# A change to a kernel

A Trainium2 kernel in raw Bass. Each change is traced through the code before it is run; then its result is given, and at the end why.

## The inputs

From the reference program:

~~~python
D_MODEL = 1024
BATCH = 1
SEQ = 1024
DEPTH = 1
D_MIX = D_MODEL
NSA_HEADS = 8
NSA_KV_HEADS = 2
NSA_HEAD_DIM = 64
NSA_WIDTH = NSA_HEADS * NSA_HEAD_DIM
NSA_KV_WIDTH = NSA_KV_HEADS * NSA_HEAD_DIM
CMP_LEN = 32
CMP_STRIDE = 16
CMP_HIDDEN = 2 * NSA_HEAD_DIM
SLC_BLOCK = 64
SLC_TOPN = 16
WINDOW = 512
Q_BLOCK = 128
HG_HEADS = 4
HG_KEY_DIM = 128
HG_VAL_DIM = 128
HG_WIDTH = HG_HEADS * HG_VAL_DIM
HG_CHUNK = 64
ROPE_THETA = 500000.0
ROT_DIM = NSA_HEAD_DIM // 4
D_FF = 4 * D_MODEL
EPS = 1e-6
NEG = -1e30
IN_SPLITS = (NSA_WIDTH, NSA_KV_WIDTH, NSA_KV_WIDTH, NSA_KV_WIDTH, NSA_KV_WIDTH,
             NSA_KV_WIDTH, NSA_KV_WIDTH, NSA_HEADS * 3,
             HG_HEADS * HG_KEY_DIM, HG_HEADS * HG_KEY_DIM, HG_WIDTH, HG_WIDTH)
D_IN = sum(IN_SPLITS)
kernel_name = 'hymba_nsa_hgrn2_block'
_drawn_inputs = setup_inputs
def setup_inputs(seed: int = 0) -> dict:
    key = jax.random.key(seed)
    ks = jax.random.split(key, 18)
    f32 = jnp.float32
    def w(k, shape, fan_in):
        return jax.random.normal(k, shape, f32) * fan_in ** -0.5
    def gain(k, shape):
        return 1.0 + 0.02 * jax.random.normal(k, shape, f32)
    L = DEPTH
    return {
        'x': jax.random.normal(ks[0], (BATCH, SEQ, D_MODEL), f32),
        'attn_norm': gain(ks[1], (L, D_MODEL)),
        'w_in': w(ks[2], (L, D_MODEL, D_IN), D_MODEL),
        'q_norm': gain(ks[3], (L, NSA_HEAD_DIM)),
        'k_norm': gain(ks[4], (L, NSA_HEAD_DIM)),
        'cmp_pe_k': 0.02 * jax.random.normal(ks[5], (L, CMP_LEN, NSA_HEAD_DIM), f32),
        'cmp_w1_k': w(ks[6], (L, CMP_LEN * NSA_HEAD_DIM, CMP_HIDDEN), CMP_LEN * NSA_HEAD_DIM),
        'cmp_w2_k': w(ks[7], (L, CMP_HIDDEN, NSA_HEAD_DIM), CMP_HIDDEN),
        'cmp_pe_v': 0.02 * jax.random.normal(ks[8], (L, CMP_LEN, NSA_HEAD_DIM), f32),
        'cmp_w1_v': w(ks[9], (L, CMP_LEN * NSA_HEAD_DIM, CMP_HIDDEN), CMP_LEN * NSA_HEAD_DIM),
        'cmp_w2_v': w(ks[10], (L, CMP_HIDDEN, NSA_HEAD_DIM), CMP_HIDDEN),
        'nsa_out_norm': gain(ks[11], (L, NSA_WIDTH)),
        'hgrn_lb': 0.5 * jax.random.normal(ks[12], (L + 1, HG_HEADS * HG_KEY_DIM), f32),
        'hgrn_out_norm': gain(ks[13], (L, HG_VAL_DIM)),
        'w_out': w(ks[14], (L, D_MIX, D_MODEL), D_MIX),
        'mlp_norm': gain(ks[15], (L, D_MODEL)),
        'w_mlp_in': w(ks[16], (L, D_MODEL, D_FF), D_MODEL),
        'w_mlp_out': w(ks[17], (L, D_FF, D_MODEL), D_FF),
    }
def setup_inputs(seed=0):
    import zlib
    import numpy as np
    out = dict(_drawn_inputs(seed))
    spreads = {}
    factors = {'attn_norm': 3.052,
     'q_norm': 7.249,
     'k_norm': 8.0,
     'cmp_pe_k': 47.903,
     'nsa_out_norm': 36.96,
     'hgrn_out_norm': 7.829,
     'mlp_norm': 11.148,
     'cmp_pe_v': 8.0}
    for name, (base, spread) in spreads.items():
        noise = np.random.default_rng([zlib.crc32(name.encode()), seed]).standard_normal(out[name].shape)
        drawn = base * np.exp(spread * noise) if base else spread * noise
        out[name] = __import__('jax').numpy.asarray(drawn.astype(out[name].dtype))
    for name, factor in factors.items():
        out[name] = (out[name] * factor).astype(out[name].dtype)
    return out
~~~

## The kernel

This version passes the check below. Parts that the changes do not touch are left out, as marked.

~~~python
import numpy as np
import concourse.bass as bass
from concourse import mybir
F32 = mybir.dt.float32
F32R = mybir.dt.float32r
BF16 = mybir.dt.bfloat16
I32 = mybir.dt.int32
ALU = mybir.AluOpType
ACT = mybir.ActivationFunctionType
AX = mybir.AxisListType.X
P = 128
S = 1024
D = 1024
NT = S // P
KC = D // P
NH, NG, DK = 8, 2, 64
HPG = NH // NG
CMP_LEN, CMP_STRIDE = 32, 16
NCMP = (S - CMP_LEN) // CMP_STRIDE + 1
NCP = NCMP + 1
WIN_T = 512 // P
HH = 4
FF = 4096
BW = 512
# ... lines 25 to 27 left out
NSAW = 1304
# ... lines 29 to 35 left out
def constants():
# ... lines 37 to 41 left out
    eye = np.eye(P, dtype=np.float32)
    masks = np.zeros((P, 3 * P), np.float32)
# ... lines 44 to 52 left out
    for n, b in enumerate(LEVELS):
        same = (i[:, None] // (2 * b)) == (i[None, :] // (2 * b))
        tree[:, n * P:(n + 1) * P] = same & (i[:, None] % (2 * b) < b) & (i[None, :] % (2 * b) >= b)
    tree[:, len(LEVELS) * P:] = np.eye(P)
    return {"c_rope": rope, "c_eye": eye, "c_masks": as_bf16(masks), "c_cmask": as_bf16(cmask),
            "c_valid": np.ascontiguousarray(valid), "c_tree": tree}
class Steps:
    def __init__(self, sem):
        self.sem, self.base, self.n = sem, 0, 0
    def mark(self, ins):
        self.n += 1
        return ins.then_inc(self.sem, 1)
# ... lines 65 to 68 left out
    def enter(self, trip, per):
        self.start, self.per = self.base + self.n, per
        self.base, self.n = trip * per + self.start, 0
    def leave(self, trips):
        assert self.n == self.per, (self.n, self.per)
        self.base, self.n = self.start + trips * self.per, 0
class Items:
    def __init__(self):
# ... lines 77 to 85 stand in the diff
        self.order = []
        out = {}
        for j in range(-1, len(self.items)):
            if j == -1:
                self._prep(0)
            elif j == PREP_AT:
                self._prep(1)
            if j >= 0:
                kind, hh, t, tiles = self.items[j]
                n = 4 if kind == "cmp" else len(tiles)
                self.of[j] = []
                for g0 in range(0, n, 4):
                    self.of[j].append(len(self.groups))
                    self.groups.append(dict(item=j, first=g0, n=min(4, n - g0)))
        use_a = use_v = use_pt = 0
        for m, g in enumerate(self.groups):
            if g["item"] is None:
                g["act"], g["dve"] = True, True
            else:
                g["act"] = m % 2 == 0 or g["n"] <= 1
                g["dve"] = not g["act"]
                g["pt"] = use_pt % PT_SLOTS
                g["ptn"] = use_pt
                use_pt += 1
            use_a += g["act"]
# ... lines 111 to 126 stand in the diff
    at = {"small": 197376}
    base = (nc.sbuf_base + 31) // 32 * 32
    def sb(name, shape, dt, offset=None):
        if offset is None:
            n = 2 if dt == BF16 else 4
            for k in shape[1:]:
                n *= k
            n = (n + 31) // 32 * 32
            offset = at["small"]
            at["small"] += n
        return nc.alloc_sbuf_tensor_at(name, list(shape), dt, offset=base + offset)
    HT_H = sb("hT_high", [P, KC, S], F32R, 0)
    HT_L = sb("hT_low", [P, KC, S], F32R, 32768)
    RING = 4
# ... lines 141 to 143 left out
    NSA_AT, FM_AT, HV_AT = 90112, 131840, 164608
    nsa = sb("nsa", [P, NT, NSAW], F32, NSA_AT)
# ... lines 146 to 152 left out
    rtmp = sb("rope_products", [P, 4, 14 * 8], F32, HV_AT + 9216)
    hsum, hrs_a, hrs_t, hrstd = (sb(n, [P, NT, 20], F32, HV_AT + 11264 + 640 * i)
                                 for i, n in enumerate(("h_sums", "h_rsqrt_a", "h_rsqrt_t", "h_rstd")))
    w1 = sb("cmp_w1", [P, 2, CMP_LEN, P], F32, HV_AT)
    kcab = sb("cmp_tokens", [P, 2, S], F32)
# ... lines 158 to 168 stand in the diff
    hK0 = sb("hgrn_k0", [P, BW], F32, 16384)
    hQ = sb("hgrn_qd", [P, 2, BW], F32, 24576)
    hK = sb("hgrn_kd", [P, 2, BW], F32, 28672)
    hD = sb("hgrn_diff", [P, 2, BW], F32, 32768)
    hE = sb("hgrn_exp", [P, 2, BW], F32, 36864)
# ... lines 174 to 184 left out
    h1_H = sb("hidden_high", [P, 4, S], F32R, NSA_AT)
    h1_L = sb("hidden_low", [P, 4, S], F32R, NSA_AT + 16384)
# ... lines 187 to 191 left out
    eye = sb("eye", [P, P], F32)
# ... lines 193 to 203 left out
    coef = sb("coef", [P, 2, NT, 2], F32, 63776)
    cmx = sb("cmp_max", [P, 3, NT], F32, 63904)
# ... lines 206 to 211 left out
    ps = nc.alloc_psum_tensor("ps", [P, 8, BW], F32)
# ... lines 213 to 255 left out
    t_full = sem("t_full")
    t_act = sem("t_bank_emptied_by_act")
    t_dve = sem("t_bank_emptied_by_dve")
    qk_done = sem("qk_done")
    max_done = sem("max_done")
    exp_done = sem("exp_done")
    csum_done = sem("csum_done")
    pv_done = sem("pv_done")
    o_free = sem("o_free")
    att_step = sem("att_step")
# ... lines 266 to 317 left out
    def split_chunk(eng, n, n4, j, width=BW, first=False):
# ... lines 319 to 325 left out
        eng.tensor_tensor(w_low[:, s, 0:width], w_raw[:, s, 0:width],
                          w_high[:, s, 0:width].bitcast(F32), ALU.subtract).then_inc(w_split, 1)
    def three_passes(out_ap, a_hl, b_hl, first, last):
        ins = None
# ... lines 330 to 370 left out
    def high_rows(act, r, t):
        for j in range(2):
            n = 2 * t + j
            act.wait_ge(rowsT_done, 16 * r + n + 1)
            nc.scalar.activation(hT_slice(HT_H, j, t), bank4(n % 4), ACT.Copy).then_inc(rows_high, 1)
    def low_rows(dve, r, t):
        for j in range(2):
            n = 2 * t + j
            dve.wait_ge(rows_high, 16 * r + n + 1)
            nc.vector.tensor_tensor(hT_slice(HT_L, j, t), bank4(n % 4), hT_slice(HT_H, j, t).bitcast(F32),
                                    ALU.subtract).then_inc(rows_low, 1)
# ... lines 382 to 387 left out
    def root_act(act, bufs, width):
        sums, _, log, root = bufs
# ... lines 390 to 392 left out
        act.activation(root, log, ACT.Exp, scale=-0.5).then_inc(root_ready, 1)
    def root_dve(dve, bufs, width):
# ... lines 395 to 397 left out
        vnorm.mark(dve.tensor_scalar(a, sums, 1.0 / width, EPS, ALU.mult, ALU.add))
        vnorm.mark(dve.tensor_tensor(t, r, r, ALU.mult))
        vnorm.wait(dve)
        vnorm.mark(dve.tensor_tensor(t, t, a, ALU.mult))
        vnorm.wait(dve)
        vnorm.mark(dve.tensor_scalar(t, t, -0.5, 1.5, ALU.mult, ALU.add))
        vnorm.wait(dve)
        vnorm.mark(dve.tensor_tensor(r, r, t, ALU.mult))
        vnorm.wait(dve)
    hid2 = nsa[:, 0, KC0:KC0 + 2 * P]
    hid_e = nsa[:, 1, KC0:KC0 + P].rearrange("p (g n) -> p g n", g=NG)[:, :, 0:NCMP]
    hid_ps = ps[:, 5:7, 0:NCMP]
    pre_x = [fm[:, n // 4, 2 * (n % 4):2 * (n % 4) + 2, :, :].rearrange("p c h t -> p (c h t)") for n in range(8)]
    pre_e = [kcab[:, i, :] for i in range(2)]
    it = Items()
    def key_stack(tensor, m):
# ... lines 414 to 426 stand in the diff
            old = [u for u in it.groups if u.get("ptn") == n][0]
            eng.wait_ge(pv_done, ib + (old["item"] + 1))
    def tree_halves(ap, b):
        v = ap.rearrange("p (n c) -> p n c", c=2 * b)
        return v[:, :, 0:b], v[:, :, b:2 * b]
    def per_head(ap):
        return ap.rearrange("p (h t) -> p h t", h=HH)
    ngain = nsa[:, 0, KC0:KC0 + BW]
    hgain = nsa[:, 0, KW0:KW0 + P]
    eg = [nsa[:, 1 + i, KC0:KC0 + BW] for i in range(2)]
    junk_mix = [nsa[:, 5 + i, KC0:KC0 + BW] for i in range(2)]
    osq = [nsa[:, 3 + i, KC0:KC0 + BW] for i in range(2)]
# ... lines 439 to 442 left out
    with nc.Block() as block:
        @block.sync
        def _(sp):
            for t in range(NT):
                sp.dma_start(x_in[:, t, :], x[0, t * P:(t + 1) * P, :]).then_inc(x_loaded[t], 16)
            for j in range(KC):
                load_chunk(sp, 0, j, w_in0[j * P:(j + 1) * P, 2 * BW:NSAW], TAIL, first=j < RING)
            for pair, col0 in enumerate((0, HQ0, HI0)):
                if pair == 2:
                    sp.wait_ge(prep_done, 1)
                    for kv, w in enumerate((cmp_w1_k, cmp_w1_v)):
                        for a in range(2):
                            sp.dma_start(w1[a * DK:(a + 1) * DK, kv, :, :], w[0].rearrange("(j d) h -> d j h", d=DK))\
                                .then_inc(c2_loaded, 16)
                with sp.Fori(0, 2) as i:
                    n = (i + (1 + 2 * pair)) * KC
                    for j in range(KC):
                        load_chunk(sp, n, j, w_in0[j * P:(j + 1) * P, bass.ds(i * BW + col0, BW)])
# ... lines 461 to 470 stand in the diff
                        sp.wait_ge(st_ready, NT + 1)
                        for t in range(NT):
                            sp.dma_start(x1[:, t, :], x[0, t * P:(t + 1) * P, :]).then_inc(x2_loaded, 16)
                    load_chunk(sp, W_OUT_AT, blk * KC + k, w_out[0, k * P:(k + 1) * P, blk * BW:(blk + 1) * BW])
            sp.wait_ge(rows_ready, 2 * NT)
            sp.dma_start(gain2[:], mlp_norm[0].partition_broadcast(P)).then_inc(g2_loaded, 16)
            with sp.Fori(0, NF) as i:
                for j in range(KC):
                    load_chunk(sp, i * 16 + MLP_AT, j, w_mlp_in[0, j * P:(j + 1) * P, bass.ds(i * BW, BW)])
                for j in range(KC):
                    half, fc = divmod(j, 4)
                    load_chunk(sp, i * 16 + MLP_AT, KC + j,
                               w_mlp_out[0, bass.ds(i * BW + fc * P, P), half * BW:(half + 1) * BW])
            for t in range(NT):
                sp.wait_ge(res_out, 16 * (NF + 1) - NT + t + 1)
                sp.dma_start(out[0, t * P:(t + 1) * P, :], x1[:, t, :]).then_inc(out_sent, 16)
            sp.wait_ge(out_sent, 16 * NT)
        @block.gpsimd
        def _(pool):
# ... lines 490 to 492 left out
            for j in range(KC):
                split_chunk(pool, 0, 0, j, TAIL, first=j < RING)
            for pair in range(3):
                with pool.Fori(0, 2) as i:
                    for j in range(KC):
                        split_chunk(pool, (i + (1 + 2 * pair)) * KC, (i + (1 + 2 * pair)) * 2, j)
# ... lines 499 to 501 left out
            for n in range(4):
                if n >= 2:
                    pool.wait_ge(t_full, 2 * (n - 1))
                col = (KS0, KW0)[n // 2] + (n % 2) * DK
                stage_head(n, n % 2, nsa[:, :, col:col + DK])
# ... lines 507 to 513 stand in the diff
            pool.memset(hone[:], 1.0).then_inc(fill_set, 1)
            pool.memset(hA[:], 0.0).then_inc(fill_set, 1)
            pool.memset(hQ[:, :, :], 0.0).then_inc(fill_set, 1)
            pool.memset(hK[:, :, :], 0.0).then_inc(fill_set, 1)
            pool.wait_ge(fill_set, 1)
            pool.memset(hone[:].rearrange("p (n t) -> p n t", t=P)[:, :, 0:1], 0.0).then_inc(fill_set, 1)
            for n in range(4):
                f2 = fm[:, 1, 2 * n:2 * n + 2, :, :].rearrange("p c h t -> p (c h t)")
                pool.tensor_scalar(hk[:, 2 * n:2 * n + 2, :].rearrange("p c x -> p (c x)"), f2, -1.0, 1.0,
                                   ALU.mult, ALU.add).then_inc(k_done, 1)
            pool.wait_ge(bc_done, 4)
            with pool.Fori(0, NT) as c:
                bc = fm[:, 1, bass.ds(c, 1), :, :].rearrange("p a h t -> p (a h t)")
                k_c = hk[:, bass.ds(c, 1), :].rearrange("p a x -> p (a x)")
                def keys(n):
# ... lines 529 to 536 left out
                    pool.tensor_tensor(tree_halves(hK[:, n % 2, :], LEVELS[n])[0], tree_halves(k_c, LEVELS[n])[0],
                                       tree_halves(hE[:, n % 2, :], LEVELS[n])[0], ALU.mult).then_inc(kk_ready, 1)
# ... lines 539 to 554 left out
                pool.tensor_tensor(hKd[:], k_c, hEe[:, 1, :], ALU.mult).then_inc(kd_ready, 1)
# ... lines 556 to 561 left out
        def _(act):
# ... lines 563 to 584 left out
            def evacuate(b, blk, dst):
# ... lines 586 to 589 left out
                act.activation(dst, ps[:, b, 0:dst.shape[-1]] if len(dst.shape) == 2 else
                               ps[:, b, :].rearrange("p (c t) -> p c t", t=P), ACT.Copy).then_inc(proj_out, 1)
# ... lines 592 to 596 left out
            for t in range(NT):
# ... lines 598 to 601 left out
                act.activation(sq[:, t % 2, :], nsa[:, t, 0:NHEADCOL * DK], ACT.Square).then_inc(sq_ready, 1)
            act.activation(gates[:, :, :], nsa[:, :, GT0:NSAW], ACT.Exp, scale=-1.0).then_inc(gates_exp, 1)
            act.wait_ge(sq_summed, NT)
            root_act(act, head_bufs, DK)
            with act.Fori(0, 2) as i:
                for b in range(8):
                    c, half = divmod(b, 2)
                    evacuate(b, i + 3, fm[:, bass.ds(i, 1), 4 * half:4 * half + 4, c, :].rearrange("p a c t -> p (a c) t"))
            act.wait_ge(smallT, 1)
            act.activation(peT[:, :, :].rearrange("p a j -> p (a j)"), ps[:, 0, 0:2 * CMP_LEN], ACT.Copy).then_inc(smallT_out, 1)
            act.activation(lb[:, 0:2, :].rearrange("p a h -> p (a h)"), ps[:, 0, 64:64 + 2 * HH], ACT.Copy).then_inc(smallT_out, 1)
            act.wait_ge(hid_step, 3)
            act.activation(lb[:, 2:4, :], lb[:, 2:4, :], ACT.Exp).then_inc(lb_exp, 1)
            for kv in range(2):
                act.wait_ge(hid_full, kv + 1)
                act.activation(hid_e, hid_ps, ACT.Exp, scale=-1.0).then_inc(hid_exp, 1)
                act.wait_ge(cmp_full, kv + 1)
                if kv == 0:
                    act.activation(kc_H[:, :, :].rearrange("p g n -> p (g n)"), ps[:, 0, 0:P], ACT.Copy).then_inc(cmp_high, 1)
            act.wait_ge(pool_set, 2)
            for a in range(2):
                act.activation(vc[a * DK:(a + 1) * DK, a, :, :].rearrange("p g d -> p (g d)"),
                               ps[a * DK:(a + 1) * DK, 7, 0:P], ACT.Copy).then_inc(cmp_high, 1)
            for n in range(8):
                if n >= 2:
                    act.wait_ge(pre_done, n - 1)
                else:
                    act.wait_ge(proj_out, 40)
                act.activation(pre_e[n % 2], pre_x[n], ACT.Exp, scale=-1.0).then_inc(pre_exp, 1)
            with act.Fori(0, 2) as i:
                for t in range(NT):
# ... lines 633 to 664 stand in the diff
                    for m in it.of[j]:
                        if it.groups[m]["act"]:
# ... lines 667 to 675 stand in the diff
            act.wait_ge(o_free, 72)
            for n in range(4):
                f2 = fm[:, 1, 2 * n:2 * n + 2, :, :].rearrange("p c h t -> p (c h t)")
                if n >= 2:
                    act.wait_ge(bc_done, n - 1)
                act.activation(hlf[:, n % 2, :], f2, ACT.Ln).then_inc(ln_done, 1)
            with act.Fori(0, NT) as c:
                bc = fm[:, 1, bass.ds(c, 1), :, :].rearrange("p a h t -> p (a h t)")
                for n, b in enumerate(LEVELS):
# ... lines 685 to 689 left out
                    act.activation(e2, d2, ACT.Exp).then_inc(e_half, 1)
                    act.activation(e1, d1, ACT.Exp, scale=-1.0).then_inc(e_ready, 1)
                act.wait_ge(st_ready, c + 1)
                act.activation(hEe[:, 0, :], bc, ACT.Exp).then_inc(eb_ready, 1)
                act.wait_ge(de_ready, c + 1)
                act.activation(hEe[:, 1, :], hDe[:], ACT.Exp).then_inc(ee_ready, 1)
                act.wait_ge(KT_full, c + 1)
                act.activation(hKT[:], ps[:, 3, :], ACT.Copy).then_inc(KT_ready, 1)
                act.wait_ge(st_full, c + 1)
                act.activation(hv[:, 0, bass.ds(c, 1), :].rearrange("p a x -> p (a x)"), ps[:, 2, :], ACT.Copy)\
# ... lines 700 to 702 left out
            for t in range(NT):
                if t >= 2:
                    act.wait_ge(ysum_ready, t - 1)
                act.activation(junk_mix[t % 2], nsa[:, t, 0:BW], ACT.Square, accum_out=ssq[:, t:t + 1]).then_inc(ysum_ready, 1)
# ... lines 707 to 711 left out
                act.activation(eg[t % 2], hv[:, 1, t, :], ACT.Exp, scale=-1.0).then_inc(eg_ready, 1)
# ... lines 713 to 728 left out
            with act.Fori(0, NF) as i:
                def high(b):
                    act.wait_ge(sqd, i * 8 + (b + 1))
                    c, half = divmod(b, 2)
                    act.activation(h1_H[:, c, half * BW:(half + 1) * BW], relu2[:, b % 4, :], ACT.Copy).then_inc(h_high, 1)
# ... lines 734 to 743 left out
        def _(dve):
            dve.wait_ge(c_loaded, 16 * NCONST)
            def rows(t):
                if t >= 2:
                    dve.wait_ge(rowsT_done, 2 * (t - 1))
                dve.scalar_tensor_tensor(row[:, t % 2, :], x_in[:, t, :], rstd[:, t:t + 1], gain_row[:],
                                         ALU.mult, ALU.mult).then_inc(rows_ready, 1)
# ... lines 751 to 757 left out
            for t in range(NT):
                dve.wait_ge(sq_ready, t + 1)
                dve.tensor_reduce(hsum[:, t, 0:NHEADCOL],
                                  sq[:, t % 2, :].rearrange("p (h d) -> p h d", d=DK), AX, ALU.add).then_inc(sq_summed, 1)
# ... lines 762 to 816 left out
            for kv in range(2):
# ... lines 818 to 836 left out
                dve.tensor_tensor(hid2.rearrange("p (g a n) -> p g a n", g=NG, a=2)[:, :, :, 0:NCMP],
                                  hid_ps.unsqueeze(2).to_broadcast([P, NG, 2, NCMP]),
                                  hid_e.unsqueeze(2).to_broadcast([P, NG, 2, NCMP]), ALU.mult).then_inc(hid_ready, 1)
                if kv == 0:
                    dve.wait_ge(cmp_high, 1)
                    dve.tensor_tensor(kc_L[:, :, :].rearrange("p g n -> p (g n)"), ps[:, 0, 0:P],
                                      kc_H[:, :, :].rearrange("p g n -> p (g n)").bitcast(F32), ALU.subtract).then_inc(cmp_low, 1)
            pr = Steps(pre_step)
            for n in range(8):
                e = pre_e[n % 2]
                dve.wait_ge(pre_exp, n + 1)
                pr.mark(dve.tensor_scalar(e, e, 1.0, None, ALU.add))
                pr.wait(dve)
                pr.mark(dve.reciprocal(e, e))
                pr.wait(dve)
                if n < 4:
                    dve.tensor_tensor(pre_x[n], pre_x[n], e, ALU.mult).then_inc(pre_done, 1)
                else:
                    for c in range(2):
                        x3 = pre_x[n][:, c * BW:(c + 1) * BW].rearrange("p (h t) -> p h t", t=P)
                        e3 = e[:, c * BW:(c + 1) * BW].rearrange("p (h t) -> p h t", t=P)
                        pr.mark(dve.tensor_tensor(x3, e3, lb[:, 1, :].unsqueeze(2).to_broadcast([P, HH, P]), ALU.mult))
                        pr.wait(dve)
                        ins = dve.tensor_tensor(x3, x3, lb[:, 0, :].unsqueeze(2).to_broadcast([P, HH, P]), ALU.add)
# ... lines 861 to 867 stand in the diff
                i = g * 2 + pr
                tb, ab, vb, ib = i * len(it.groups) + 8, i * it.n_act + 8, i * it.n_dve + 8, i * len(it.items)
                def prep(hh):
# ... lines 871 to 877 stand in the diff
                    if kind != "cmp":
                        sv = scores_view(j)
# ... lines 880 to 886 stand in the diff
                                      cmx[:, 0, :].unsqueeze(2).to_broadcast([P, NT, NCP]), ALU.subtract).then_inc(max_done, 1)
                def finalize(j):
# ... lines 889 to 895 stand in the diff
                        y = nsa[:, :, bass.ds(ycol, DK)]
                        at_.mark(dve.reciprocal(cmx[:, 2, :], cmx[:, 1, :]))
                        at_.wait(dve)
                        at_.mark(dve.tensor_tensor(cmx[:, 2, :], cmx[:, 2, :],
# ... lines 900 to 906 stand in the diff
                    c = coef[:, hh, t, :]
                    dve.wait_ge(exp_done, ib + (j + 1))
                    at_.mark(dve.reciprocal(c, rsums[:, hh, t, :]))
                    at_.wait(dve)
# ... lines 911 to 943 stand in the diff
                    at_.enter(g * 2 + pr, 2 * (3 + 3 * NT))
                    att_dve(g, pr)
            at_.leave(4)
            dve.wait_ge(fill_set, 5)
            dve.wait_ge(t_full, 8 + 4 * len(it.groups))
            dve.memset(hst[:], 0.0).then_inc(st_ready, 1)
            for n in range(4):
# ... lines 951 to 953 left out
                dve.tensor_tensor_scan(f2, hone[:], hlf[:, n % 2, :], 0.0, ALU.mult, ALU.add).then_inc(bc_done, 1)
# ... lines 955 to 957 left out
            with dve.Fori(0, NT) as c:
                sst.enter(c, HH - 1)
                q_c = fm[:, 0, bass.ds(c, 1), :, :].rearrange("p a h t -> p (a h t)")
                def merge(u):
# ... lines 962 to 965 left out
                    dve.copy_predicated(per_head(hA[:]), tree[:, u, :].unsqueeze(1).to_broadcast([P, HH, P]),
                                        per_head(ps[:, u % 2, :])).then_inc(A_merged, 1)
                dve.wait_ge(st_ready, c + 1)
                for n, b in enumerate(LEVELS):
# ... lines 970 to 972 left out
                    dve.tensor_tensor(tree_halves(hQ[:, n % 2, :], b)[1], tree_halves(q_c, b)[1],
                                      tree_halves(hE[:, n % 2, :], b)[1], ALU.mult).then_inc(q_ready, 1)
# ... lines 975 to 977 left out
                dve.tensor_tensor(hQe[:], q_c, hEe[:, 0, :], ALU.mult).then_inc(qe_ready, 1)
# ... lines 979 to 989 left out
            for t in range(NT):
# ... lines 991 to 1000 left out
                dve.tensor_tensor(gt, gt, eg[t % 2], ALU.mult).then_inc(mg_ready, 1)
# ... lines 1002 to 1004 left out
            for t in range(NT):
# ... lines 1006 to 1013 left out
                dve.tensor_tensor(row2[:, t % 2, BW:D], o, hv[:, 1, t, :], ALU.mult).then_inc(rows_ready, 1)
# ... lines 1015 to 1017 left out
            def add_banks(full, count, used, half):
                for t in range(NT):
# ... lines 1020 to 1024 left out
                    dve.tensor_tensor(xs, ps[:, t, :], xs, ALU.add).then_inc(res_out, 1)
# ... lines 1026 to 1029 left out
            for g in range(2):
                root_dve(dve, cols_of(48 + 4 * g, 52 + 4 * g), D)
                for t in range(4 * g, 4 * g + 4):
# ... lines 1033 to 1036 left out
                    dve.scalar_tensor_tensor(row2[:, t % 2, :], x1[:, t, :], rstd[:, 48 + t:49 + t], gain2[:],
                                             ALU.mult, ALU.mult).then_inc(rows_ready, 1)
# ... lines 1039 to 1041 left out
            with dve.Fori(0, NF) as i:
# ... lines 1043 to 1048 left out
                for b in range(8):
                    dve.wait_ge(m1_out, i * 8 + (b + 1))
                    dve.tensor_tensor(relu2[:, b % 4, :], relu[:, b % 4, :], relu[:, b % 4, :], ALU.mult).then_inc(sqd, 1)
# ... lines 1052 to 1057 left out
        def _(pe):
# ... lines 1059 to 1061 left out
            def compress_pe(pe):
# ... lines 1063 to 1066 left out
                nc.tensor.transpose(ps[:, 0, 64:64 + 2 * HH], lb_rows[:], eye[0:2 * HH, 0:2 * HH]).then_inc(smallT, 1)
# ... lines 1068 to 1116 left out
            for m in range(8):
# ... lines 1118 to 1120 left out
                if m >= 2:
                    pe.wait_ge(t_dve, m - 1)
                stack_half(pe, m, n % 2, half)
            pe.wait_ge(m_loaded, 32)
            def att_pe(g, pr):
                i = g * 2 + pr
                ab, vb, ib = i * it.n_act + 8, i * it.n_dve + 8, i * len(it.items)
                def bank_free(m):
                    if m < 2:
                        pe.wait_ge(t_act, ab)
                        pe.wait_ge(t_dve, vb)
                        return
                    u = it.groups[m - 2]
                    if u["act"]:
                        pe.wait_ge(t_act, ab + u["act_after"])
                    if u["dve"]:
                        pe.wait_ge(t_dve, vb + u["dve_after"])
                def prep(hh):
                    pe.wait_ge(stage_ready, i * 2 + (4 + hh + 1))
                    for half, m in enumerate(it.prep[hh]):
                        bank_free(m)
# ... lines 1142 to 1148 stand in the diff
                        for t in range(NT):
                            o = ps[:, s_, t * NCP:(t + 1) * NCP]
                            for k_ in (kc_H, kc_L):
                                ins = nc.tensor.matmul(o, QT[:, hh, t * P:(t + 1) * P],
                                                       k_[:, bass.ds(g, 1), :].rearrange("p a n -> p (a n)"),
                                                       start=False, stop=t == NT - 1 and k_ is kc_L, skip_group_check=True)
                        ins.then_inc(qk_done, 1)
                        return
                    br = int(kind == "win")
                    w = max(2, len(tiles)) * P
                    nb = 1 if w <= BW else 2
                    mask_at = {(nb - 1, len(tiles) * P // nb - P): 1}
                    if br and t >= WIN_T:
# ... lines 1162 to 1168 stand in the diff
                                                   k_[:, br, bass.ds(g, 1), tiles[0] * P + b * (w // nb):tiles[0] * P + (b + 1) * (w // nb)]
# ... lines 1170 to 1176 stand in the diff
                    pe.wait_ge(exp_done, ib + (j + 1))
                    for m in it.of[j]:
# ... lines 1179 to 1192 stand in the diff
                            pe.wait_ge(t_act, ab + u["act_after"])
                        else:
                            pe.wait_ge(t_dve, vb + u["dve_after"])
                        for q in range(u["n"]):
                            lhs = pT[:, u["pt"], q * P:(q + 1) * P]
# ... lines 1198 to 1220 stand in the diff
            with pe.Fori(0, NG) as g:
                with pe.Fori(0, 2) as pr:
                    att_pe(g, pr)
            pe.wait_ge(bc_done, 4)
            with pe.Fori(0, NT) as c:
                def product(u, lhs, rhs):
                    for h in range(HH):
                        ins = nc.tensor.matmul(ps[:, u % 2, h * P:(h + 1) * P], lhs(h), rhs(h), start=True, stop=True)
# ... lines 1229 to 1237 left out
                product(7, lambda h: hK0[:, h * P:(h + 1) * P],
                        lambda h: fm[:, 0, bass.ds(c, 1), h, :].rearrange("p a t -> p (a t)"))
                pe.wait_ge(kd_ready, c + 1)
                for h in range(HH):
                    ins = nc.tensor.transpose(ps[:, 3, h * P:(h + 1) * P], hKd[:, h * P:(h + 1) * P], eye[:])
# ... lines 1243 to 1266 left out
            with pe.Fori(0, NF) as i:
# ... lines 1268 to 1270 left out
                for j in range(KC):
                    half, fc = divmod(j, 4)
                    s_ = (KC + j) % RING
# ... lines 1274 to 1291 left out
def kernel(**inputs):
# ... lines 1293 to 1300 left out
    for name, a in data.items():
        arrays[f"in_{name}_dram"] = a
        args.append(nc.dram_tensor(f"in_{name}_dram", a.shape, _mybir.dt.from_np(a.dtype), kind="ExternalInput").ap())
# ... lines 1304 to 1307 left out
~~~

## The check

Each version is built for the chip and then run in the instruction-level simulator with its race detector on. The run must end, and the outputs must be finite and agree with the reference within bounds. A version can fail by a data race, a semaphore race, a deadlock, NaN or inf, wrong values, a read of memory that it has not written, or a refusal by the build. The simulator fills memory that was never written with NaN and refuses most reads of bytes that still belong to an earlier tile. The race detector takes semaphore waits and drains, with what follows from them, as order. Queue order serves between TensorE's matmuls and transposes, except in the row-tile case below; on another engine it does not order a compute instruction's write after an earlier compute instruction's read, whatever the distance. It also counts as data races, when nothing orders them, two engines on one PSUM bank and 32-partition quadrant, reads included; two matmuls from different row tiles of one tiling mode into one bank and quadrant; and two Pool instructions in which different Q7 cores both read or both write the same 16 partitions, the cores being counted from each operand's start partition. A wait on an engine's compute instruction covers its earlier compute instructions. Most reads of SBUF or PSUM bytes last written under another tensor's name are refused, padding included.

## Change 1, to the kernel above

~~~diff
--- before.py
+++ after.py
@@ -77,9 +77,10 @@
         self.items = []
         for hh in range(2):
             self.items.append(("cmp", hh, 0, []))
-            for t in range(NT):
-                self.items.append(("slc", hh, t, list(range(t + 1))))
-                self.items.append(("win", hh, t, list(range(max(0, t - WIN_T), t + 1))))
+            for k in range(NT // 2):
+                for t in (2 * k, 2 * k + 1):
+                    self.items.append(("slc", hh, t, list(range(t + 1))))
+                    self.items.append(("win", hh, t, list(range(max(0, t - WIN_T), t + 1))))
         self.per_head = len(self.items) // 2
         self.groups, self.of = [], {}
         self.prep = {}
@@ -111,16 +112,37 @@
             use_v += g["dve"]
             g["act_after"], g["dve_after"] = use_a, use_v
         self.n_act, self.n_dve, self.n_pt = use_a, use_v, use_pt
+        self.place()
         assert use_pt % PT_SLOTS == 0 and len(self.groups) % 2 == 0
-    def alloc(self, j):
-        kind, hh, t, _ = self.items[j]
-        return 9 * hh + (0 if kind == "cmp" else 1 + t)
+    def place(self):
+        last = [-1] * S_BANKS
+        self.banks, self.before = [], []
+        for j, (kind, _, _, tiles) in enumerate(self.items):
+            order = sorted(range(S_BANKS), key=lambda b: (self.output_near(last[b], j), last[b]))
+            mine = sorted(order[:1 if len(tiles) <= 4 else 2])
+            self.banks.append(mine)
+            self.before.append([last[b] for b in mine if last[b] >= 0])
+            for b in mine:
+                last[b] = j
+    def output_near(self, u, j):
+        near = u >= 0 and self.items[u][0] == "cmp" and j < u + AHEAD + 3
+        return near
+    def pair(self, j):
+        hh, k = divmod(j, self.per_head)
+        return NT * hh + (k - 1) // 2
+    def pair_end(self, n):
+        return (NT + 1) * (n // NT) + 2 + n % NT
     def _prep(self, hh):
         self.prep[hh] = [len(self.groups), len(self.groups) + 1]
         for half in range(2):
             self.groups.append(dict(item=None, hh=hh, half=half, n=4))
 PREP_AT = 9
-PT_SLOTS = 5
+PT_SLOTS = 10
+P_SLOTS = 4
+AHEAD = 3
+S_BANKS = 5
+T_BANK = 5
+O_BANK = 7
 def program(nc, x, attn_norm, w_in, q_norm, k_norm, cmp_pe_k, cmp_w1_k, cmp_w2_k, cmp_pe_v, cmp_w1_v,
             cmp_w2_v, nsa_out_norm, hgrn_lb, hgrn_out_norm, w_out, mlp_norm, w_mlp_in, w_mlp_out,
             c_rope, c_eye, c_masks, c_cmask, c_valid, c_tree, out):
@@ -158,11 +180,11 @@
     KS_H = sb("k_high", [P, 2, NG, S], F32R, 0)
     KS_L = sb("k_low", [P, 2, NG, S], F32R, 16384)
     QT = sb("q_stack", [P, 2, S], F32R, 32768)
-    probs = sb("probs", [P, 2, S], F32, 40960)
-    pT = sb("probs_T", [P, PT_SLOTS, BW], F32, 49152)
+    probs = sb("probs", [P, P_SLOTS, S], F32, 65536)
+    pT = sb("probs_T", [P, PT_SLOTS, BW], F32, 40960)
     masks = sb("masks", [P, 3 * P], BF16, 61440)
     cmask = sb("cmask", [P, NT * NCP], BF16, 62464)
-    cdiff = sb("cmp_diff", [P, BW], F32, 59392)
+    cdiff = sb("cmp_diff", [P, BW], F32, 81920)
     stage = sb("stage", [P, 2, NT, 2, DK], F32, 197376)
     hk = sb("hgrn_k", [P, NT, BW], F32, 0)
     hlf = sb("hgrn_logf", [P, 2, 2 * BW], F32, 16384)
@@ -414,13 +436,13 @@
         return tensor[:, m // 4, (m // 2) % 2, (m % 2) * BW:(m % 2 + 1) * BW]
     def stack_half(pe, m, slot, half):
         for q in range(4):
-            ins = nc.tensor.transpose(ps[:, 4 + m % 2, q * P:(q + 1) * P],
+            ins = nc.tensor.transpose(ps[:, T_BANK + m % 2, q * P:(q + 1) * P],
                                       stage[:, slot, 4 * half + q, :, :].rearrange("p a d -> p (a d)"), eye[:])
         ins.then_inc(t_full, 1)
     def scores_view(j):
         w = len(it.items[j][3]) * P
-        b = 2 * (j % 2)
-        return ps[:, b, 0:w] if w <= BW else ps[:, b:b + 2, 0:w // 2]
+        b = it.banks[j]
+        return ps[:, b[0], 0:w] if w <= BW else ps[:, b[0]:b[1] + 1:b[1] - b[0], 0:w // 2]
     def pt_free(eng, m, ib):
         n = it.groups[m]["ptn"] - PT_SLOTS
         if n >= 0:
@@ -461,10 +483,10 @@
             sp.wait_ge(w_used, 8 * len(blocks))
             sp.dma_start(masks[:], c_masks.bitcast(BF16)).then_inc(m_loaded, 16)
             sp.dma_start(cmask[:], c_cmask.bitcast(BF16)).then_inc(m_loaded, 16)
+            sp.wait_ge(o_free, 72)
             for blk in range(2):
                 for k in range(KC):
                     if blk == 0 and k == RING:
-                        sp.wait_ge(o_free, 72)
                         sp.dma_start(tree[:, :, :].rearrange("p n t -> p (n t)"), c_tree).then_inc(t_loaded, 16)
                         sp.dma_start(ngain, nsa_out_norm[0].partition_broadcast(P)).then_inc(g_loaded, 16)
                         sp.dma_start(hgain, hgrn_out_norm[0].partition_broadcast(P)).then_inc(g_loaded, 16)
@@ -507,7 +529,9 @@
             with pool.Fori(0, NG) as g:
                 with pool.Fori(0, 2) as pr:
                     for hh in range(2):
-                        pool.wait_ge(t_full, (g * 2 + pr) * len(it.groups) + (6 + 2 * hh))
+                        done = it.prep[hh][1] + 1
+                        per = -(-(2 * len(it.groups) + done + 2 - 2 * hh) // 3)
+                        pool.wait_ge(t_full, (g * 2 + pr) * per + (6 + 2 * hh))
                         stand_alone(pool)
                         stage_head(None, hh, nsa[:, :, bass.ds(g * 256 + pr * 128 + hh * DK, DK)])
             pool.wait_ge(o_free, 72)
@@ -633,32 +657,33 @@
                     evacuate(t, i + 5, hv[:, bass.ds(i, 1), t, :].rearrange("p a c -> p (a c)"))
             for m in range(8):
                 act.wait_ge(t_full, m + 1)
-                act.activation(key_stack(KS_H, m), ps[:, 4 + m % 2, :], ACT.Copy).then_inc(t_act, 1)
+                act.activation(key_stack(KS_H, m), ps[:, T_BANK + m % 2, :], ACT.Copy).then_inc(t_act, 1)
             def att_act(g, pr):
                 i = g * 2 + pr
                 tb, ab, ib = i * len(it.groups) + 8, i * it.n_act + 8, i * len(it.items)
                 def prep(hh):
                     for half, m in enumerate(it.prep[hh]):
                         act.wait_ge(t_full, tb + (m + 1))
-                        act.activation(QT[:, hh, half * BW:(half + 1) * BW], ps[:, 4 + m % 2, :], ACT.Copy).then_inc(t_act, 1)
+                        act.activation(QT[:, hh, half * BW:(half + 1) * BW], ps[:, T_BANK + m % 2, :], ACT.Copy).then_inc(t_act, 1)
                 def exponentials(j):
                     kind, hh, t, tiles = it.items[j]
                     act.wait_ge(max_done, ib + (j + 1))
-                    act.wait_ge(t_full, tb + (it.of[j - 2][-1] + 1 if j >= 2 else 0))
+                    act.wait_ge(t_full, tb + (it.of[j - P_SLOTS][-1] + 1 if j >= P_SLOTS else 0))
                     if kind == "cmp":
-                        act.activation(probs[:, j % 2, 0:BW], cdiff[:], ACT.Exp).then_inc(exp_done, 1)
+                        act.activation(probs[:, j % P_SLOTS, 0:BW], cdiff[:], ACT.Exp).then_inc(exp_done, 1)
                         return
-                    if j in (2, it.per_head + 2):
+                    if j in (P_SLOTS, it.per_head + P_SLOTS):
                         act.wait_ge(csum_done, i * 2 + (hh + 1))
                     sv = scores_view(j)
                     w = len(tiles) * P
-                    o = probs[:, j % 2, 0:w]
+                    o = probs[:, j % P_SLOTS, 0:w]
                     if len(sv.shape) == 3:
                         o = o.rearrange("p (a b) -> p a b", a=2)
                     act.activation(o, sv, ACT.Exp, bias=negmax[:, j:j + 1],
                                    accum_out=rsums[:, hh, t, int(kind == "win"):int(kind == "win") + 1]).then_inc(exp_done, 1)
                 prep(0)
                 exponentials(0)
+                exponentials(1)
                 for j in range(len(it.items)):
                     if j == PREP_AT:
                         prep(1)
@@ -667,9 +692,9 @@
                             act.wait_ge(t_full, tb + (m + 1))
                             pt_free(act, m, ib)
                             n = it.groups[m]["n"] * P
-                            act.activation(pT[:, it.groups[m]["pt"], 0:n], ps[:, 4 + m % 2, 0:n], ACT.Copy).then_inc(t_act, 1)
-                    if j + 1 < len(it.items):
-                        exponentials(j + 1)
+                            act.activation(pT[:, it.groups[m]["pt"], 0:n], ps[:, T_BANK + m % 2, 0:n], ACT.Copy).then_inc(t_act, 1)
+                    if j + 2 < len(it.items):
+                        exponentials(j + 2)
             with act.Fori(0, NG) as g:
                 with act.Fori(0, 2) as pr:
                     att_act(g, pr)
@@ -861,7 +886,7 @@
                         ins.then_inc(pre_done, 1) if c else pr.mark(ins)
             for m in range(8):
                 dve.wait_ge(t_act, m + 1)
-                dve.tensor_tensor(key_stack(KS_L, m), ps[:, 4 + m % 2, :], key_stack(KS_H, m).bitcast(F32),
+                dve.tensor_tensor(key_stack(KS_L, m), ps[:, T_BANK + m % 2, :], key_stack(KS_H, m).bitcast(F32),
                                   ALU.subtract).then_inc(t_dve, 1)
             at_ = Steps(att_step)
             def att_dve(g, pr):
@@ -871,7 +896,7 @@
                     for half, m in enumerate(it.prep[hh]):
                         dve.wait_ge(t_act, ab + it.groups[m]["act_after"])
                         q = QT[DK:P, hh, half * BW:(half + 1) * BW]
-                        dve.tensor_tensor(q, ps[DK:P, 4 + m % 2, :], q.bitcast(F32), ALU.subtract).then_inc(t_dve, 1)
+                        dve.tensor_tensor(q, ps[DK:P, T_BANK + m % 2, :], q.bitcast(F32), ALU.subtract).then_inc(t_dve, 1)
                 def maximum(j):
                     kind, hh, t, tiles = it.items[j]
                     dve.wait_ge(qk_done, ib + (j + 1))
@@ -880,7 +905,7 @@
                         dve.tensor_reduce(negmax[:, j:j + 1], sv, AX if len(sv.shape) == 2 else mybir.AxisListType.XY,
                                           ALU.max, negate=True).then_inc(max_done, 1)
                         return
-                    sv = ps[:, 2 * (j % 2), :].rearrange("p (t n) -> p t n", n=NCP)
+                    sv = ps[:, it.banks[j][0], :].rearrange("p (t n) -> p t n", n=NCP)
                     at_.mark(dve.tensor_reduce(cmx[:, 0, :], sv, AX, ALU.max))
                     at_.wait(dve)
                     dve.tensor_tensor(cdiff[:].rearrange("p (t n) -> p t n", n=NCP), sv,
@@ -889,7 +914,6 @@
                     kind, hh, t, tiles = it.items[j]
                     head3 = g * 12 + pr * 6 + 3 * hh
                     ycol = g * 256 + pr * 128 + hh * DK
-                    bank = 6 + it.alloc(j) % 2
                     if kind == "slc":
                         return
                     if kind == "cmp":
@@ -900,7 +924,7 @@
                                                    gates[:, :, bass.ds(head3, 1)].rearrange("p t a -> p (t a)"), ALU.mult))
                         at_.wait(dve)
                         dve.wait_ge(pv_done, ib + (j + 1))
-                        dve.tensor_tensor(y, ps[:, bank, :].rearrange("p (t d) -> p t d", d=DK),
+                        dve.tensor_tensor(y, ps[:, it.banks[j][0], :].rearrange("p (t d) -> p t d", d=DK),
                                           cmx[:, 2, :].unsqueeze(2).to_broadcast([P, NT, DK]), ALU.mult).then_inc(o_free, 1)
                         return
                     y = nsa[:, t, bass.ds(ycol, DK)]
@@ -911,33 +935,35 @@
                     at_.mark(dve.tensor_tensor(c, c, gates[:, t, bass.ds(head3 + 1, 2)], ALU.mult))
                     at_.wait(dve)
                     dve.wait_ge(pv_done, ib + (j + 1))
-                    dve.wait_ge(o_free, i * 18 + (hh * 9 + 1 + t))
-                    at_.mark(dve.scalar_tensor_tensor(y, ps[:, bank, 0:DK], coef[:, hh, t, 0:1], y, ALU.mult, ALU.add))
+                    dve.wait_ge(o_free, i * 18 + (hh * 9 + 1))
+                    o0 = it.pair(j) % 4 * 2 * DK
+                    at_.mark(dve.scalar_tensor_tensor(y, ps[:, O_BANK, o0:o0 + DK], coef[:, hh, t, 0:1], y, ALU.mult, ALU.add))
                     at_.wait(dve)
-                    dve.scalar_tensor_tensor(y, ps[:, bank, DK:2 * DK], coef[:, hh, t, 1:2], y, ALU.mult, ALU.add)\
+                    dve.scalar_tensor_tensor(y, ps[:, O_BANK, o0 + DK:o0 + 2 * DK], coef[:, hh, t, 1:2], y, ALU.mult, ALU.add)\
                         .then_inc(o_free, 1)
                 prep(0)
                 maximum(0)
+                maximum(1)
                 for j in range(len(it.items)):
                     if j == PREP_AT:
                         prep(1)
-                    if j + 1 < len(it.items):
-                        maximum(j + 1)
+                    if j + 2 < len(it.items):
+                        maximum(j + 2)
                     kind, hh, t, tiles = it.items[j]
                     if kind == "cmp":
                         dve.wait_ge(exp_done, ib + (j + 1))
-                        dve.tensor_reduce(cmx[:, 1, :], probs[:, j % 2, 0:BW].rearrange("p (t n) -> p t n", n=NCP),
+                        dve.tensor_reduce(cmx[:, 1, :], probs[:, j % P_SLOTS, 0:BW].rearrange("p (t n) -> p t n", n=NCP),
                                           AX, ALU.add).then_inc(csum_done, 1)
                     for m in it.of[j]:
                         if it.groups[m]["dve"]:
                             dve.wait_ge(t_full, tb + (m + 1))
                             pt_free(dve, m, ib)
                             n = it.groups[m]["n"] * P
-                            dve.tensor_copy(pT[:, it.groups[m]["pt"], 0:n], ps[:, 4 + m % 2, 0:n]).then_inc(t_dve, 1)
-                    if j:
-                        if it.items[j - 1][0] == "cmp":
-                            dve.wait_ge(csum_done, i * 2 + (it.items[j - 1][1] + 1))
-                        finalize(j - 1)
+                            dve.tensor_copy(pT[:, it.groups[m]["pt"], 0:n], ps[:, T_BANK + m % 2, 0:n]).then_inc(t_dve, 1)
+                    if j >= 2:
+                        if it.items[j - 2][0] == "cmp":
+                            dve.wait_ge(csum_done, i * 2 + (it.items[j - 2][1] + 1))
+                        finalize(j - 2)
                 finalize(len(it.items) - 1)
             with dve.Fori(0, NG) as g:
                 with dve.Fori(0, 2) as pr:
@@ -1142,7 +1168,13 @@
                         stack_half(pe, m, hh, half)
                 def scores(j):
                     kind, hh, t, tiles = it.items[j]
-                    s_ = 2 * (j % 2)
+                    banks = it.banks[j]
+                    s_ = banks[0]
+                    for u in it.before[j]:
+                        if u > j - AHEAD:
+                            pe.wait_ge(exp_done, ib + (u + 1))
+                        if it.items[u][0] == "cmp":
+                            pe.wait_ge(o_free, i * 18 + (it.items[u][1] * 9 + 1))
                     if kind == "cmp":
                         pe.wait_ge(t_dve, vb + it.groups[it.prep[hh][1]]["dve_after"])
                         nc.tensor.matmul(ps[:, s_, :], masks[:, 0:P], cmask[:], start=True, stop=False, skip_group_check=True)
@@ -1162,7 +1194,7 @@
                         mask_at[(0, 0)] = 2
                     ms = [(b, c, k) for (b, c), k in mask_at.items()]
                     for b in range(nb):
-                        o = ps[:, s_ + b, 0:w // nb]
+                        o = ps[:, banks[b], 0:w // nb]
                         mine = [(c, k) for bb, c, k in ms if bb == b]
                         for n, k_ in enumerate((KS_H, KS_L)):
                             ins = nc.tensor.matmul(o, QT[:, hh, t * P:(t + 1) * P],
@@ -1170,7 +1202,7 @@
                                                    .rearrange("p a n -> p (a n)"),
                                                    start=n == 0, stop=n == 1 and not mine, skip_group_check=True)
                         for q, (c, k) in enumerate(mine):
-                            ins = nc.tensor.matmul(ps[:, s_ + b, c:c + P], masks[:, 0:P], masks[:, k * P:(k + 1) * P],
+                            ins = nc.tensor.matmul(ps[:, banks[b], c:c + P], masks[:, 0:P], masks[:, k * P:(k + 1) * P],
                                                    start=False, stop=q == len(mine) - 1, skip_group_check=True)
                     ins.then_inc(qk_done, 1)
                 def transposes(j):
@@ -1179,14 +1211,13 @@
                         bank_free(m)
                         u = it.groups[m]
                         for q in range(u["n"]):
-                            ins = nc.tensor.transpose(ps[:, 4 + m % 2, q * P:(q + 1) * P],
-                                                      probs[:, j % 2, (u["first"] + q) * P:(u["first"] + q + 1) * P], eye[:])
+                            ins = nc.tensor.transpose(ps[:, T_BANK + m % 2, q * P:(q + 1) * P],
+                                                      probs[:, j % P_SLOTS, (u["first"] + q) * P:(u["first"] + q + 1) * P], eye[:])
                         ins.then_inc(t_full, 1)
                 def outputs(j):
                     kind, hh, t, tiles = it.items[j]
-                    a = it.alloc(j)
-                    if kind != "win" and a >= 2:
-                        pe.wait_ge(o_free, i * 18 + (a - 1))
+                    if kind == "slc" and it.pair(j) >= 4:
+                        pe.wait_ge(o_free, i * 18 + it.pair_end(it.pair(j) - 4))
                     for m in it.of[j]:
                         u = it.groups[m]
                         if u["act"]:
@@ -1198,23 +1229,25 @@
                             if kind == "cmp":
                                 for half in range(2):
                                     t2 = 2 * q + half
-                                    ins = nc.tensor.matmul(ps[:, 6 + a % 2, t2 * DK:(t2 + 1) * DK], lhs,
+                                    ins = nc.tensor.matmul(ps[:, it.banks[j][0], t2 * DK:(t2 + 1) * DK], lhs,
                                                            vc[:, half, bass.ds(g, 1), :].rearrange("p a d -> p (a d)"),
                                                            start=True, stop=True)
                             else:
                                 n = u["first"] + q
                                 c, v0 = (DK, VW0) if kind == "win" else (0, VS0)
-                                ins = nc.tensor.matmul(ps[:, 6 + a % 2, c:c + DK], lhs, nsa[:, tiles[n], bass.ds(g * DK + v0, DK)],
+                                c += it.pair(j) % 4 * 2 * DK
+                                ins = nc.tensor.matmul(ps[:, O_BANK, c:c + DK], lhs, nsa[:, tiles[n], bass.ds(g * DK + v0, DK)],
                                                        start=n == 0, stop=n == len(tiles) - 1)
                     ins.then_inc(pv_done, 1)
                 prep(0)
-                scores(0)
+                for j in range(AHEAD):
+                    scores(j)
                 for j in range(len(it.items)):
                     if j == PREP_AT:
                         prep(1)
-                    if j + 1 < len(it.items):
-                        scores(j + 1)
                     transposes(j)
+                    if j + AHEAD < len(it.items):
+                        scores(j + AHEAD)
                     if j:
                         outputs(j - 1)
                 outputs(len(it.items) - 1)
~~~

### Trace

1. Hunks in order.
- `Items`: same item order (slc t, win t). `place()` gives each item one or two banks from 0 to 4 and records `before`. `pair`/`pair_end` are new. PT_SLOTS is 10, P_SLOTS 4, AHEAD 3, T_BANK 5, O_BANK 7.
- SBUF: probs to 65536 with four slots, pT to 40960 with ten, cdiff to 81920.
- Transposes move to banks 5 and 6; score views use the placed banks.
- sp: the `o_free` wait of 72 moves ahead of all w_out loads.
- pool: a new t_full threshold for staging.
- act, dve, pe: scores run three ahead, maxima and exponentials two. The slc/win outputs share bank 7 at `it.pair(j) % 4 * 2 * DK`; the cmp output reuses its score bank.

2. Counts. cmp has one group. The slc items have 1,1,1,1,2,2,2,2 groups, which is 12, and the win items (1 to 5 tiles) also 12. That is 25 per head and 50 in all, plus 4 prep groups. Thus 50 % 10 == 0 and 54 is even, so both asserts hold. Items number 34, per_head 17.

3. SBUF bytes. pT takes 40960 + 10*2048 = 61440, ending where masks starts. probs takes 65536 + 16384 = 81920, then cdiff to 83968, below NSA_AT 90112. Does a weight ring sit in 65536–90112? Its allocation lines are left out. The first probs write follows scores, which follow `pe.wait_ge(m_loaded, 32)`, and the mask loads follow `sp.wait_ge(w_used, 8 * len(blocks))`, so earlier weights are consumed by then. The later w_out loads wait `o_free` 72, the last DVE finalize, which itself waited for the last pv_done. Both ends are ordered.

4. Pool threshold. For i = 0 it is 6 + 2*hh, as before. For i >= 1, slot hh must have been transposed in trip i-1: t_full >= 8 + (i-1)*54 + done. With hh=0, done=2: per = ceil(112/3) = 38. The thresholds are 44, 82, 120 against needed 10, 64, 118. For hh=1, prep[1] stands behind the groups of items 0 to 8; done is at least 13 and x = done is at most 54, so i*per >= (i-1)*54 + x holds for i = 1, 2, 3. The threshold also stays below the count reached before the matching prep, so no hang arises here.

5. Score banks. Item 0 takes bank 0, item 1 bank 1, item 2 bank 2. Their `before` lists are empty, so does a later trip overwrite unread scores? In the previous trip PE waited `exp_done` for every item in `transposes`, and each exponential waited `max_done`; all readers are covered. A cmp bank is guarded by the `o_free` wait at its next use. A two-bank view slices `b[0]:b[1]+1:b[1]-b[0]`, which gives exactly two banks.

6. Is there a cycle in the lookahead? PE trip j does transposes(j), scores(j+3), outputs(j-1). scores(j+3) can wait for the exponential of j+2 at most; ACT issues that in its trip j, after group copies of j that PE has already fed. It needs maximum(j+2), in DVE trip j, whose scores were issued in PE trip j-1. A cmp bank is kept for u+6 or later when another is free; scores(u+6) comes in PE trip u+3, after outputs(u) in trip u+1, and finalize(u) is in DVE trip u+2. The pT slots free after ten groups, at least five items back. No cycle appears.

7. The last finalizes: the loop ends with finalize(31), then `finalize(len(it.items) - 1)` is 33. Item 32 is slc and returns at once, so the omission loses nothing. Step counts stay 3 per cmp and 3 per win.

8. Key stacks on banks 5 and 6: the lines that order PE after the hv evacuation of bank 6 are left out; nothing is concluded from them.

9. Output bank 7. Do accumulations disturb each other? Each item's matmuls run contiguously; a later `start` clears bits of the bank, but earlier groups are complete, so data survives. pair_end(n) = 9*(n//8) + 2 + n%8 matches the o_free count after that pair's win, so columns are not overwritten early.

10. The same bank by engine, though. Does anything keep PE out of bank 7 while DVE reads it? Take item 2 (win, t=0, pair 0) and item 3 (slc, t=1, pair 1). DVE finalize(2) runs in trip 4: it waits pv_done for item 2, then reads `ps[:, O_BANK, o0:o0 + DK]` with o0 = 0. PE writes outputs(3) in trip 4 at columns 128 to 191 of bank 7. Its only o_free wait is `if kind == "slc" and it.pair(j) >= 4`, false for pair 1. Before, alternating banks 6 and 7 kept consecutive pairs apart.

11. Could other waits of PE supply that order? Before outputs(3), PE does transposes(4), waiting exp_done of 4 and the bank_free of groups 4 and earlier, then scores(7), then the pT copy of item 3. DVE's side of these reaches only to maximum(5) and the copy of item 3, all issued in trips up to 3, ahead of finalize(2) in trip 4. None follows the read. In the other direction, finalize(2) waits only for item 2's pv_done, not item 3's. So the read of bank 7 and the write of bank 7 are unordered.

12. For a middle trip with pair 5, the wait is for pair 1's end only, so pairs 2 to 4 may still be under DVE's read. The Trainium skill's PSUM page says TensorE writes collide with VectorE reads on one bank and quadrant even at disjoint columns; all 128 partitions are in use here. The stated check counts this as a data race.

13. Weighing: space, asserts, lookahead and slot reuse close. The bank 7 conflict exists on every head pair, from items 2 and 3 of the first trip, with no wait to close it. The forecast is a data race by PSUM bank conflict between PE's outputs and DVE's finalize.

Verdict before the run: it fails with a data race (chance of passing: 6 in 100).

### Result

The version failed with a data race.

~~~text
PsumBankConflict: PSUM bank conflict (core 0): DVE READ(ps) and the earlier PE WRITE(ps) both use PSUM bank 7, partitions 0-31, and nothing orders them: the earlier instruction is PE instruction #1658 and engine DVE is only synchronized with PE instructions through #1651.
Prior Instruction I-5579 :  PE Matmult out=[dt.float32@ps_set+3712:[[4096, 128], [1, 64]]] in=[dt.float32@nsa_54_set:R[PE_tmp_5577][[10432, 128], [1, 64]], dt.float32@probs_T_73_set+1664:[[5120, 128], [1, 128]]] start_tensor_calc=False stop_tensor_calc=True tile_size=(128, 128) tile_position=(0, 0)  update:S[pv_done]++1
Current Instruction I-2947 : DVE TensorScalarPtr wait:S[o_free]>=R[DVE_tmp_2944] out=[dt.float32@nsa_54_set:R[DVE_tmp_2912][[10432, 128], [1, 64]]] in=[dt.float32@ps_set+3584:[[4096, 128], [1, 64]], dt.float32@coef_118_set:[[32, 128], [1, 1]], dt.float32@nsa_54_set:R[DVE_tmp_2912][[10432, 128], [1, 64]]] op0=AluOpType.mult reverse0=False op1=AluOpType.add reverse1=False apply_transpose=False is_tensor_scalar_addr=False is_scalar_tensor_tensor=True is_tensor_tensor_scan=False negate_second_output=False  update:S[att_step]++1
~~~

## Trying a fix

Steps 10 to 12 found this fault. The PE write at `ps_set+3712` is bank 7, column 128: `outputs(3)`, pair 1. The DVE read at `ps_set+3584` is column 0: `finalize(2)`, pair 0. DVE is synchronized only through PE #1651, short of #1658. Each slc output must wait for the preceding pair's finalize, not the fourth preceding one.

~~~diff
--- before.py
+++ after.py
@@ -1217,6 +1217,6 @@
                 def outputs(j):
                     kind, hh, t, tiles = it.items[j]
-                    if kind == "slc" and it.pair(j) >= 4:
-                        pe.wait_ge(o_free, i * 18 + it.pair_end(it.pair(j) - 4))
+                    if kind == "slc":
+                        pe.wait_ge(o_free, i * 18 + it.pair_end(it.pair(j) - 1))
                     for m in it.of[j]:
                         u = it.groups[m]
~~~

`pair_end(-1)` is 0, `pair_end(0)` is 2 and `pair_end(7)` is 9, so each slc waits for exactly the earlier reads of bank 7. The new risk is a cycle: PE trip j+2 waits for `finalize(j)` in DVE trip j+2. That needs `scores(j+4)` from PE trip j+1 and `transposes(j+2)`, issued before the wait; pT reuse reaches back at least five items. No cycle follows. A hidden fault in later trips or left-out lines remains possible. Chance of passing: 88 in 100.

The patched version passed the check.

The run confirms that the added `o_free` order clears the conflict and that the five score banks and the lookahead complete in the simulator; the patched version was not run on a chip. It cures the fault. It gives up overlap of PE's slc/win outputs with DVE's reads of earlier pairs, so the four column slots no longer buy any. Two alternating output banks would be another place to mend, but the scores, transposes and outputs already take all eight banks, so one would have to be taken from the scores or the transposes. Pair 0's wait adds nothing: `transposes(2)` already follows the previous trip's DVE reads through `max_done` and `exp_done`.

## Why change 1 failed

The deciding rule is that two engines on one PSUM bank and quadrant need an order even at disjoint columns. It comes from the stated check and the Trainium skill's PSUM page. Before the change, `6 + a % 2` and the wait on `a - 1` gave that order, since a bank's next writer followed its last reader.

A chip is exposed too: that page measured `PSUM_COLLISION` and wrong reads even at disjoint columns when the accesses overlap in time.

The trace in hindsight. Steps 10 and 11 decided it. Step 12 says too much: before `outputs(11)` of pair 5, PE waits for DVE's copy of item 11's first group, which DVE issues in trip 11 after `finalize(6)` and `finalize(8)`, so the reads of pairs 2 and 3 are ordered and only pair 4's `finalize(10)` is not.

The recounts hold: 25 groups per head, 54 in all, pool thresholds 44, 82, 120 against 10, 64, 118. For hh=1 done is exactly 13, giving 49, 90, 131 against 21, 75, 129.

Step 8 and the weight-ring part of step 3 rested on left-out lines. The patched version keeps the probs, pT and cdiff layout, the pool threshold, the three-ahead order, the five-bank placement of step 5 and the key stacks on banks 5 and 6. Its pass settles these doubts for the simulator.

To carry over. When outputs that alternated between two PSUM banks are packed into columns of one bank, check that waits, directly or through a chain, order each TensorE write against every other engine's access to the same bank and quadrant; a wait sized only to column reuse does not give that order.
